# A change to a kernel

A Trainium2 kernel in raw Bass. Each change is traced through the code before it is run; then its result is given, and at the end why.

## The inputs

From the reference program:

~~~python
D_MODEL = 1024
BATCH = 1
SEQ = 2048
DEPTH = 1
DEC_BATCH = 8
DEC_SEQ = 1
PAST_LEN = 512
PAGE_SIZE = 128
PLE_DIM = 256
LRU_WIDTH = 512
LRU_BLOCKS = 8
LRU_BLOCK = LRU_WIDTH // LRU_BLOCKS
CONV_WIDTH = 4
ATT_HEADS = 4
ATT_HD = 64
ATT_WIDTH = ATT_HEADS * 2 * ATT_HD
MIX_WIDTH = LRU_WIDTH + ATT_WIDTH
IN_WIDTH = 2 * LRU_WIDTH + 3 * ATT_WIDTH
SPLITS = (LRU_WIDTH, 2 * LRU_WIDTH, 2 * LRU_WIDTH + ATT_WIDTH, 2 * LRU_WIDTH + 2 * ATT_WIDTH)
ROT_DIM = ATT_HD // 4
ROPE_THETA = 500000.0
Q_BLOCK = 128
D_FF = -(-8 * D_MODEL // (3 * 256)) * 256
NEG_INF = -1e30
kernel_name = 'hymba_rglru_diffattn_decode_step'
~~~

The reference program's inputs, by name, type and shape:

~~~text
x_prompt: float32 [1, 2048, 1024]
x_sample: float32 [8, 1, 1024]
cache_k: float32 [1, 40, 128, 4, 128]
cache_v: float32 [1, 40, 128, 4, 128]
state_conv: float32 [1, 8, 3, 512]
state_h: float32 [1, 8, 512]
page_table: int32 [8, 4]
p_prompt: float32 [1, 1, 2048, 256]
p_sample: float32 [1, 8, 1, 256]
norm_pre_mix: float32 [1, 1024]
w_in: float32 [1, 1024, 2560]
conv_w: float32 [1, 4, 512]
conv_b: float32 [1, 512]
lru_w_a: float32 [1, 8, 64, 64]
lru_b_a: float32 [1, 8, 64]
lru_w_x: float32 [1, 8, 64, 64]
lru_b_x: float32 [1, 8, 64]
lru_L: float32 [1, 512]
lambda_q1: float32 [1, 64]
lambda_k1: float32 [1, 64]
lambda_q2: float32 [1, 64]
lambda_k2: float32 [1, 64]
subln_g: float32 [1, 128]
w_out: float32 [1, 1024, 1024]
norm_post_mix: float32 [1, 1024]
norm_pre_ffn: float32 [1, 1024]
ffn_w_gate: float32 [1, 1024, 2816]
ffn_w_up: float32 [1, 1024, 2816]
ffn_w_down: float32 [1, 2816, 1024]
norm_post_ffn: float32 [1, 1024]
ple_w_gate: float32 [1, 1024, 1024]
ple_w_proj: float32 [1, 256, 1024]
ple_norm: float32 [1, 1024]
~~~

## The kernel

This version passes the check below. Parts that the changes do not touch are left out, as marked.

~~~python
from contextlib import ExitStack
import numpy as np
import concourse.bass as bass
from concourse import mybir
F32 = mybir.dt.float32
F32R = mybir.dt.float32r
I32 = mybir.dt.int32
ALU = mybir.AluOpType
ACT = mybir.ActivationFunctionType
AX = mybir.AxisListType.X
P = 128
D = 1024
SEQ = 2048
GROUP = 512
GROUPS = SEQ // GROUP
TILES = GROUP // P
NS = 8
WIDE = GROUP + NS
KD = D // P
LRU = 512
LC = LRU // P
# ... lines 22 to 37 left out
class Chain:
    def __init__(self, eng, sem, base=0):
        self.eng, self.sem, self.base, self.n = eng, sem, base, 0
    def __call__(self, instruction):
        self.n += 1
        instruction.then_inc(self.sem, 1)
        self.eng.wait_ge(self.sem, self.base + self.n)
def wait_if_any(eng, sem, count):
    if not isinstance(count, int) or count > 0:
        eng.wait_ge(sem, count)
# ... lines 48 to 51 left out
def project(nc, io, split, pool_turn, shared, ahead):
    ctx = ExitStack()
    ident, ident_r, mask, nlam, sub_gain = shared
    kk, vv, qq, k_in, v_in, q_in, held, free = ahead
    at = [first for first, _ in free]
    def sb(name, shape, dt=F32):
        size = int(np.prod(shape[1:])) * (2 if dt == mybir.dt.bfloat16 else 4)
        size += -size % 32
        n = next(n for n, (_, end) in enumerate(free) if at[n] + size <= end)
        at[n] += size
        return nc.alloc_sbuf_tensor_at(name, shape, dt, offset=at[n] - size)
    sem = lambda name: nc.alloc_semaphore(name=name)
    CH = 10
    SLOTS = 4
    RAW = 2
    AHEAD = 2
    N_CONST = 2 + LC + 4 + 4
    JOBS = 20
# ... lines 70 to 75 stand in the diff
    ORDER = [(Q, 0), (Q, 1), (Q, 2), (Q, 3), (K, 0), (V, 0), (K, 1), (V, 1), (K, 2), (V, 2), (K, 3), (V, 3)]
    def staged(i, which, t):
        return 12 * i + ORDER.index((which, t))
    def turned(i, which, t):
        return 8 * i + 4 * which + t + 1
    def stores_of_slot(n):
        return sum(STORED[m] for m in range(n % ROWS, n + 1, ROWS))
    def wait_row_free(eng, n):
        if n < ROWS:
            return
        i, which, t = USES[n - ROWS]
        if which < V and t < TILES:
            eng.wait_ge(qk_turned, turned(i, which, t))
        if STORED[n - ROWS]:
            eng.wait_ge(rows_out[n % ROWS], 16 * stores_of_slot(n - ROWS))
    with ctx:
# ... lines 92 to 99 left out
        half_sp = sb("a_half_sp", [P, LC])
        neg_half_sp = sb("a_neg_half_sp", [P, LC])
        half_b = sb("a_half_gate_b", [P, 2, LC])
# ... lines 103 to 114 stand in the diff
        xc = sb("a_xc", [P, LC, GROUP])
        gg = sb("a_gg", [P, LC, GROUP])
        ri = sb("a_ri", [P, 2, GROUP])
        u = sb("a_u", [P, GROUP])
        aa = sb("a_aa", [P, 2, GROUP])
        rec = sb("a_rec", [P, GROUP])
        igx = sb("a_igx", [P, 2, GROUP])
# ... lines 122 to 124 left out
        rows = sb("a_rows", [P, ROWS, 512])
# ... lines 126 to 128 left out
        mask_in = rows[:, 3, 0:P]
        lam_in = rows[:, 3, P:3 * P].rearrange("p (n d) -> p n d", n=4)
        lam_t = rows[:, 3, 3 * P:].rearrange("p (n d) -> p n d", n=2)
        s_xl = sb("a_s_xl", [P, LC, NS])
        s_gg = sb("a_s_gg", [P, LC, NS])
        s_conv = sb("a_s_conv", [P, LC, TAPS - 1, NS])
# ... lines 135 to 140 stand in the diff
        SB_ = banks[6]
        def turn_bank(which, t):
            return TB[1] if which == K else TB[(t + 1) % 2]
# ... lines 144 to 157 left out
        dve_chain = sem("a_dve_chain")
# ... lines 159 to 162 left out
        lo_ready = sem("a_hT_ready")
        raw_in = [sem(f"a_raw_in{n}") for n in range(RAW)]
        w_hi = sem("a_w_hi")
        w_ready = sem("a_w_ready")
# ... lines 167 to 174 stand in the diff
        tanh_ready = sem("a_tanh_ready")
        quot_ready = sem("a_quotient_ready")
        root_ready = sem("a_root_ready")
        lru_done = sem("a_lru_done")
        rows_ready = sem("a_rows_ready")
        rows_out = [sem(f"a_rows_out{n}") for n in range(ROWS)]
# ... lines 181 to 216 left out
        def chunk_used(eng, n):
            i, c = divmod(n, CH)
            last = i == GROUPS - 1
            which = (c - 4) // 2
            if c in (4, 6):
                eng.wait_ge(half_used, 2 * i + which + 1)
# ... lines 223 to 233 stand in the diff
                sp.dma_start(x[:, 2 * pair:2 * pair + 2], x_v[i, 2 * pair:2 * pair + 2].rearrange("t p d -> p t d")).then_inc(x_in[pair], 16)
            def load_w(n):
                c = n % CH
# ... lines 237 to 241 left out
            sp.dma_start(gain[:], io["norm_pre_mix"].broadcast_to([P, D])).then_inc(norm_in, 16)
            sp.dma_start(ident[:], io["ident"]).then_inc(norm_in, 16)
# ... lines 244 to 266 left out
            for i in range(GROUPS):
                last = i == GROUPS - 1
                if last:
# ... lines 270 to 272 left out
                    sp.dma_start(state_rows[:, 0:3 * LRU], io["state_conv"][0].rearrange("b j n -> b (j n)")).then_inc(small_in, 16)
                    sp.dma_start(state_rows[:, 3 * LRU:], io["state_h"][0]).then_inc(small_in, 16)
# ... lines 275 to 283 left out
            sp.dma_start(io["conv_sample"][0, :, 2], x[0:NS, 0, 0:LRU]).then_inc(small_out, 16)
            sp.wait_ge(states_out, 2)
            sp.dma_start(io["conv_prompt"][0, 0], x[0:3, 1, 0:LRU]).then_inc(small_out, 16)
            def load_k(h):
                for a in range(2):
                    sp.dma_start(kk[a * HD:a * HD + HD, h].bitcast(F32), split["kT"][h, a, :, :, 0:GROUP].rearrange("c d t -> d c t")).then_inc(k_in[h], 16)
# ... lines 290 to 300 left out
            sp.wait_ge(w_ready, CH * GROUPS)
# ... lines 302 to 314 left out
            sp.dma_start(io["h_sample"][0], x[0:NS, 0, LRU:2 * LRU]).then_inc(small_out, 16)
            sp.wait_ge(states_out, 4)
            sp.dma_start(io["h_prompt"][0, 0].rearrange("(c p) -> c p", p=P), x[0:LC, 1, LRU:LRU + P]).then_inc(small_out, 16)
        @block.gpsimd
        def _(pool):
            pool.memset(eps[:], EPS)
            pool.memset(gate_w[:], 0.0).then_inc(ready0, 1)
            for i in range(GROUPS):
                last = i == GROUPS - 1
                def store_row(which, t):
# ... lines 325 to 327 left out
                    if t < TILES:
                        pool.dma_start((None, k_v, v_v)[which][i, t], rows[:, n % ROWS]).then_inc(rows_out[n % ROWS], 16)
                    else:
                        pool.dma_start(s_rows[which], rows[0:NS, n % ROWS]).then_inc(rows_out[n % ROWS], 16)
# ... lines 332 to 339 left out
                def store_lru(g):
                    pool.wait_ge(lru_done, LC * i + g + 1)
                    pool.sem_inc(pool_turn, 1)
                    pool.dma_start(mix_v[g, :, bass.ts(i, GROUP)], lo_out[:]).then_inc(lru_out, 16)
# ... lines 344 to 361 left out
            for n in range(ROWS):
                pool.wait_ge(rows_out[n], 16 * sum(STORED[n::ROWS]))
# ... lines 364 to 367 left out
        def _(act):
            link = Chain(act, act_chain)
            def split_in(n):
# ... lines 371 to 373 left out
                nc.scalar.activation(w[:, n % SLOTS, 0], raw[:, n % RAW], ACT.Copy).then_inc(w_hi, 1)
# ... lines 375 to 400 left out
            def norm_stats(i, pair):
# ... lines 402 to 408 left out
                nc.scalar.activation(ssq[:, 2 * pair:2 * pair + 2], ssq[:, 2 * pair:2 * pair + 2], ACT.Sqrt, bias=eps[:], scale=1.0 / D).then_inc(std_ready, 1)
            def sample_stats():
                act.wait_ge(x_in[0], 16 * GROUPS)
                link(nc.scalar.activation(junk[0:NS], x[0:NS, 0], ACT.Square, accum_out=ssq[0:NS, TILES:]))
                nc.scalar.activation(ssq[0:NS, TILES:], ssq[0:NS, TILES:], ACT.Sqrt, bias=eps[0:NS], scale=1.0 / D).then_inc(std_ready, 1)
            def hi_halves(i, t):
                col, n = t * P, P if t < TILES else NS
                for half in range(2):
# ... lines 417 to 423 stand in the diff
                act.wait_ge(job_done, JOBS * i + j + 1)
                if c < 2:
                    wait_if_any(act, xc_ready, LC * i)
                    nc.scalar.activation(xpad[:, fc, 3:], job_bank(j)[:], ACT.Copy).then_inc(job_free, 1)
# ... lines 428 to 451 stand in the diff
                if which < V:
                    act.wait_ge(qk_turned, turned(i, which, t))
                    src = turn_bank(which, t)
                else:
                    src = ACC[t]
                nc.scalar.activation(stage[:, m % STAGES, :, 0], src[:].rearrange("p (h e) -> p h e", h=HEADS), ACT.Copy).then_inc(stage_hi, 1)
# ... lines 458 to 478 left out
            for i in range(GROUPS):
                last = i == GROUPS - 1
                for c in range(8):
# ... lines 482 to 490 left out
                    if c == 1 and last:
                        act.wait_ge(states_turned, 1)
                        v = TB[0][:, 0:4 * LC * NS].rearrange("p (j c b) -> p c j b", j=4, b=NS)
                        nc.scalar.activation(s_conv[:], v[:, :, 0:3], ACT.Copy)
                        nc.scalar.activation(s_h[:], v[:, :, 3], ACT.Copy).then_inc(states_ready, 1)
# ... lines 496 to 509 stand in the diff
                        nc.scalar.activation(x[0:3, 1, 0:LRU], TB[1][0:3], ACT.Copy).then_inc(states_out, 1)
                    if c == 6:
                        for t in range(1, TILES):
                            stage_first(i, Q, t)
# ... lines 514 to 518 left out
                        gates(i, c - 2)
                for t in range(TILES):
                    stage_first(i, K, t)
# ... lines 522 to 533 stand in the diff
                        sample_chain(t)
                    if t and not last:
                        hi_halves(i + 1, t - 1)
                if not last:
                    hi_halves(i + 1, 3)
            act.wait_ge(states_turned, 3)
            nc.scalar.activation(x[0:NS, 0, LRU:2 * LRU], TB[0][0:NS], ACT.Copy).then_inc(states_out, 1)
            nc.scalar.activation(x[0:LC, 1, LRU:LRU + P], banks[7][0:LC, P:2 * P], ACT.Copy).then_inc(states_out, 1)
        @block.vector
        def _(dve):
# ... lines 544 to 547 left out
            def softplus():
# ... lines 549 to 553 left out
                V_.tensor_scalar(sp_t[:, 5], sp_t[:, 2], -1.0, 1e-30, ALU.add, ALU.max).then_inc(sp_chain_a, 1)
# ... lines 555 to 567 left out
            def split_lo(n):
                dve.wait_ge(w_hi, n + 1)
                V_.tensor_tensor(w[:, n % SLOTS, 1], raw[:, n % RAW], w[:, n % SLOTS, 0].bitcast(F32), ALU.subtract).then_inc(w_ready, 1)
            def lru_head(i, g):
# ... lines 572 to 576 left out
                V_.nop().then_inc(quot_ready, 1)
            def lru_tail(i, g):
# ... lines 579 to 584 left out
                V_.nop().then_inc(lru_done, 1)
# ... lines 586 to 594 left out
                    wait_if_any(dve, tp_done, 8 * i)
                V_.scalar_tensor_tensor(hn[0:n, t % 2], x[0:n, t % TILES], rstd[0:n, t:t + 1], gain[0:n], ALU.mult, ALU.mult).then_inc(hn_ready, 1)
            def lo_halves(i, t):
# ... lines 598 to 606 stand in the diff
                for j in range(1, TAPS):
                    link(V_.scalar_tensor_tensor(xc[:, fc], xpad[:, fc, j:j + GROUP], convw[:, fc, j:j + 1], xc[:, fc], ALU.mult, ALU.add))
# ... lines 609 to 621 stand in the diff
                cos = table[:, 0:1, :].broadcast_to([n, COMP, HALF])
                sin = table[:, 1:2, :].broadcast_to([n, COMP, HALF])
                V_.tensor_tensor(rt[0:n, 0], t1, cos, ALU.mult)
# ... lines 625 to 629 left out
                V_.nop().then_inc(rows_ready, 1)
            def stage_second(i, which, t):
                m = staged(i, which, t)
                dve.wait_ge(stage_hi, m + 1)
                src = turn_bank(which, t) if which < V else ACC[t]
                V_.tensor_tensor(stage[:, m % STAGES, :, 1], src[:].rearrange("p (h e) -> p h e", h=HEADS),
                                 stage[:, m % STAGES, :, 0].bitcast(F32), ALU.subtract).then_inc(stage_lo, 1)
                if which == V:
                    V_.nop().then_inc(rows_ready, 1)
            def over(v):
# ... lines 640 to 646 stand in the diff
                    tap = s_conv[:, :, j] if j < 3 else s_xl[:]
                    link(V_.tensor_tensor(s_w[:, 0], tap, over(convw[:, :, j]), ALU.mult))
                    link(V_.tensor_tensor(s_w[:, 7], s_w[:, 7], s_w[:, 0], ALU.add))
                V_.nop().then_inc(s_xc_ready, 1)
# ... lines 651 to 658 left out
            def sample_lru(t):
                if t == 0:
# ... lines 661 to 664 left out
                    V_.nop().then_inc(s_r_ready, 1)
                if t == 1:
                    dve.wait_ge(s_chain, 1)
                    link(V_.tensor_tensor(s_w[:, 0], s_ri[:, 0], over(sp8[:]), ALU.mult))
                    V_.nop().then_inc(s_t_ready, 1)
                    link(V_.tensor_tensor(s_w[:, 8], s_ri[:, 1], s_w[:, 7], ALU.mult))
                if t == 2:
                    dve.wait_ge(s_chain, 2)
                    link(V_.tensor_scalar(s_w[:, 3], s_w[:, 1], 1.0, None, ALU.add))
                    link(V_.reciprocal(s_w[:, 4], s_w[:, 3]))
                    link(V_.tensor_tensor(s_w[:, 5], s_w[:, 1], s_w[:, 4], ALU.mult))
                    V_.nop().then_inc(s_q_ready, 1)
                    link(V_.tensor_tensor(s_w[:, 9], s_w[:, 2], s_h[:], ALU.mult))
                if t == 3:
# ... lines 679 to 685 stand in the diff
            normed(0, 0)
            normed(0, 1)
            lo_halves(0, 0)
# ... lines 689 to 696 left out
            for i in range(GROUPS):
                last = i == GROUPS - 1
                for c in range(8):
                    if c == 6:
                        stage_second(i, Q, 0)
                    split_lo(CH * i + c + AHEAD)
                    if c == 0 and i == 0:
                        softplus()
# ... lines 705 to 716 stand in the diff
                        for t in range(TILES + (last and which == Q)):
                            rotate(i, which, t)
                    if c == 6:
                        for t in range(1, TILES):
                            stage_second(i, Q, t)
                    if c in (3, 4, 5, 7):
                        lru_tail(i, min(c - 3, 3))
                    if c in (2, 3, 4, 6):
                        lru_head(i, min(c - 2, 3))
                if not last:
                    normed(i + 1, 0)
                for t in range(TILES):
                    stage_second(i, K, t)
                    if t == 0 and not last:
                        normed(i + 1, 1)
                        split_lo(CH * (i + 1))
                    if t == 0 and last:
                        rotate(i, K, TILES)
# ... lines 735 to 741 left out
                    if t and not last:
                        lo_halves(i + 1, t - 1)
                        if t < 3:
# ... lines 745 to 751 stand in the diff
            pe.wait_ge(norm_in, 32)
            def products(out, blocks, lhs, rhs, first=True, end=True):
                for k in range(blocks):
                    for n, (a, b) in enumerate(PRODUCTS):
                        ins = nc.tensor.matmul(out, lhs(k, a), rhs(k, b), start=first and k == 0 and n == 0,
                                               stop=end and k == blocks - 1 and n == 2)
                return ins
            def turn_x(i, t):
                n = P if t < TILES else NS
                pe.wait_ge(hn_ready, 4 * i + t + 1)
                for half in range(2):
                    wait_if_any(pe, lo_ready, max(8 * i + 2 * t + half - 1, 0))
                    if i and t < TILES and half:
                        pe.wait_ge(stage_lo, staged(i - 1, K, min(t + 1, 3)) + 1)
# ... lines 766 to 769 left out
            def turn_rows(i, which, t):
                n = USE[i, which, t]
                pe.wait_ge(rows_ready, n + 1)
                if which == K:
                    pe.wait_ge(stage_lo, staged(i, *((K, t - 1) if t else (Q, 3))) + 1)
                elif t >= 2:
# ... lines 776 to 781 stand in the diff
                    pe.wait_ge(states_out, 2)
                for h in range(HEADS):
                    ins = nc.tensor.transpose(turn_bank(which, t)[:, h * P:h * P + P], rows[:, n % ROWS, h * P:h * P + P], ident[:])
# ... lines 785 to 795 left out
            def feature_job(i, j, cols, half=None):
                s, f = (CH * i + j // 2) % SLOTS, j % 2
                wv = w[:, s].rearrange("p a (k n) -> p a k n", n=256)
                if j < 4:
                    if i:
                        pe.wait_ge(stage_lo, staged(i - 1, V, j) + 1)
                else:
                    pe.wait_ge(job_free, FREES * i + j - 3)
# ... lines 804 to 830 stand in the diff
            for t in range(2):
                turn_x(0, t)
            for i in range(GROUPS):
                last = i == GROUPS - 1
                near, far = slice(0, 2 * P), slice(2 * P, GROUP)
                pe.wait_ge(w_ready, CH * i + 1)
                pe.wait_ge(lo_ready, 8 * i + 4)
# ... lines 838 to 842 left out
                feature_job(i, 1, near, 1)
                pe.wait_ge(lo_ready, 8 * i + 8)
                for j in range(2):
# ... lines 846 to 853 stand in the diff
                        pe.wait_ge(small_in, 32)
                        for m in range(4 * LC):
                            ins = nc.tensor.transpose(TB[0][:, m * NS:m * NS + NS], state_rows[:, m * P:m * P + P], ident[0:NS, 0:NS])
# ... lines 857 to 864 stand in the diff
                    which, kh = (c - 4) // 2, c % 2
# ... lines 866 to 871 stand in the diff
                            gate(i, c - 2)
                        if c == 7 and t == 1 and last:
# ... lines 874 to 876 left out
                            pe.wait_ge(stage_lo, staged(i, Q, 3) + 1)
# ... lines 878 to 886 left out
                for c in (8, 9):
                    pe.wait_ge(w_ready, CH * i + c + 1)
# ... lines 889 to 906 left out
            nc.tensor.transpose(banks[7][0:LC, P:2 * P], hlast[:], ident[:]).then_inc(states_turned, 1)
def attend_first(nc, io, split, pool_turn, shared, early, cached, ahead):
# ... lines 909 to 912 left out
    at = [first for first, _ in free]
    def sb(name, shape, dt=F32):
        size = int(np.prod(shape[1:])) * (2 if dt == mybir.dt.bfloat16 else 4)
        size += -size % 32
        n = next(n for n, (_, end) in enumerate(free) if at[n] + size <= end)
        at[n] += size
        return nc.alloc_sbuf_tensor_at(name, shape, dt, offset=at[n] - size)
    sem = lambda name: nc.alloc_semaphore(name=name)
    ident, ident_r, mask, nlam, gain = shared
# ... lines 922 to 926 left out
    before = [sum(NK[:i]) for i in range(NT + 1)]
# ... lines 928 to 937 left out
    PRING, QRING, KRING, TRING = 6, 8, 4, 8
    END = NSTEP + TURN_O + 2
    FIRST = [("m", 0), ("m", 1), ("w", 0), ("w", 1)]
    with ctx:
# ... lines 942 to 958 left out
        S = [ctx.enter_context(nc.psum_tensor(f"e_S{n}", [P, 2, 512], F32)) for n in range(2)]
# ... lines 960 to 987 left out
        def _(sp):
            def load_q(i):
                g, h, t = i // 16, i // 4 % 4, i % 4
                cols = slice((4 * g + t) * P, (4 * g + t + 1) * P)
                if i >= QRING:
                    sp.wait_ge(s_done, last_of[i - QRING] + 1)
                for half in range(2):
                    sp.dma_start(qq[half * HD:half * HD + HD, i % QRING].rearrange("p a c t -> p (a c) t").bitcast(F32),
                                 split["qT"][h, :, :, :, cols].rearrange("a c d t -> d (a c) t")).then_inc(q_in[i % QRING], 16)
# ... lines 997 to 1020 left out
        def _(pool):
            for t in range(END):
                s = t - MULT
                if 0 <= s < NSTEP:
# ... lines 1025 to 1028 left out
                    part = p[:, s % PRING, 1, 0:n]
                    nc.gpsimd.tensor_scalar(part, part, coef[:, i % TRING, 1, kc:kc + 1], 1.0, ALU.mult, ALU.mult).then_inc(t2_ready, 1)
                for h in range(NH):
                    if t == last_of[4 * h + 3] + TURN_O + 1:
                        pool.wait_ge(out_ready, h + 1)
                        pool.sem_inc(pool_turn, 1)
                        pool.dma_start(out_v[h % HEADS, :, h // HEADS * GROUP:(h // HEADS + 1) * GROUP], oT[:, h % 2]).then_inc(stored[h % 2], 16)
        @block.scalar
        def _(act):
            A = nc.scalar
            for t in range(END):
                s = t - WHI
                if 0 <= s < NSTEP:
# ... lines 1042 to 1044 left out
                    A.activation(wT[:, s % 2, 0, 0:n], WT[:, 0:n], ACT.Copy).then_inc(wt_hi, 1)
                for h in range(NH):
                    if t == last_of[4 * h + 3] + TURN_O:
# ... lines 1048 to 1050 left out
                        A.activation(oT[:, h % 2], WT[:], ACT.Copy, scale=gain[:]).then_inc(out_ready, 1)
                s = t - OUT
                if 0 <= s < NSTEP and last_of[tile_of[s]] == s:
# ... lines 1054 to 1056 left out
                    A.activation(ob[:], O[:, 1], ACT.Copy).then_inc(ob_ready, 1)
# ... lines 1058 to 1206 left out
def feed(nc, io, split, sems, pool_turn, shared, early, cached, first_stored):
    ctx = ExitStack()
    sem = lambda name: sems.enter_context(nc.semaphore(name))
    ident, ident_r, mask, nlam, sub_gain = shared
    w, raw, mixA, raw_in, split_hi, split_ready = early
    pages, qb, table, table_in, pages_in, qb_in, free = cached
    CH, SLOTS, RAW, AHEAD = 84, 4, 3, 2
    PARTS = ((0, 8), (8, 16), (16, FB))
    LO = 32
# ... lines 1216 to 1219 left out
        for part, (b0, b1) in enumerate(PARTS):
# ... lines 1221 to 1252 left out
    ALL = [(i, item) for i in range(GROUPS) for item in group_items(i)]
    at = {key: n for n, key in enumerate(ALL)}
# ... lines 1255 to 1359 left out
    with ctx:
        top = [nc.sbuf_base + -nc.sbuf_base % 64]
        def sb(name, shape, dt=F32, offset=None):
            size = int(np.prod(shape[1:])) * (2 if dt == mybir.dt.bfloat16 else 4)
            if offset is None:
                offset, top[0] = top[0], top[0] + size + -size % 32
            return nc.alloc_sbuf_tensor_at(name, shape, dt, offset=offset)
# ... lines 1367 to 1373 left out
        rows = sb("c_rows", [P, TILES, D])
# ... lines 1375 to 1383 left out
        s_hT = sb("c_s_hT", [P, KD, LO + NS], F32R)
        s_pT = sb("c_s_pT", [P, 2, LO + NS], F32R)
        a_at = top[0]
        PRING, TRING = 5, 4
# ... lines 1388 to 1431 left out
        s_row = sb("c_s_row", [NS, D])
# ... lines 1433 to 1442 left out
        S = ctx.enter_context(nc.psum_tensor("b_S", [P, 2, 512], F32))
# ... lines 1444 to 1517 left out
        def source(c):
# ... lines 1519 to 1523 left out
            if c < 74:
                part, x = (0, c - 24) if c < 32 else ((1, c - 48) if c < 56 else (2, c - 68))
# ... lines 1526 to 1598 left out
        def _(sp):
# ... lines 1600 to 1646 left out
            def load_q(i):
                g, h, t = i // 16 + 1, i // 4 % 4, i % 4
                cols = slice((4 * g + t) * P, (4 * g + t + 1) * P)
# ... lines 1650 to 1737 left out
        def _(pool):
            for n, (i, item) in enumerate(ALL):
                s = valued(n)
                if s is not None:
# ... lines 1742 to 1746 left out
                    part = p[:, s % PRING, 1, 0:size(s)]
# ... lines 1748 to 1771 left out
        def _(act):
# ... lines 1773 to 1805 left out
            def hi_halves(i, name, t):
                for half in range(2):
                    wait_done(act, i, name, t, half)
                    bank = job[i, name, t, half][0]
                    A.activation(R1[:, 4 * half:4 * half + 4, 0, t * P:t * P + P], B[bank][:].rearrange("p (k t) -> p k t", k=4), ACT.Copy).then_inc(t_hi, 1)
# ... lines 1811 to 1993 left out
        def _(dve):
# ... lines 1995 to 2052 left out
            def add_rows(i, part, d, t):
                cols = slice(d * 512, d * 512 + 512)
# ... lines 2055 to 2068 left out
            def gated(i, d, t):
# ... lines 2070 to 2074 left out
                part = prow(t)[:, d * 512:d * 512 + 512]
# ... lines 2076 to 2295 left out
        def _(pe):
            T = nc.tensor
            def products(out, blocks, lhs, rhs, first=True, end=True):
                for k in range(blocks):
                    for n, (a, b) in enumerate(PRODUCTS):
                        ins = T.matmul(out, lhs(k, a), rhs(k, b), start=first and k == 0 and n == 0,
                                       stop=end and k == blocks - 1 and n == 2)
                return ins
            def sample_products(out, blocks, lhs, rhs, first=True, end=True):
                for k in range(blocks):
                    turn = [(LO + NS, 0), (NS, 1)]
                    for rows_, part in turn[::-1] if end and k == blocks - 1 else turn:
                        ins = T.matmul(out[0:rows_], lhs(k)[:, 0:rows_], rhs(k, part), start=first and k == 0 and part == 0,
                                       stop=end and k == blocks - 1 and part == 0)
                return ins
# ... lines 2311 to 2327 left out
            def turn_sample(src):
                for k in range(KD):
                    ins = T.transpose(ST[:, k * NS:k * NS + NS], src[:, k * P:k * P + P], ident[0:NS, 0:NS])
                ins.then_inc(st_done, 1)
            def turn_sample_f(b):
                pe.wait_ge(sf_ready, b + 1)
                part = b // 8
# ... lines 2335 to 2348 left out
            def sample_features(i, b):
                for which in range(2):
                    weights(i, gate_chunk(b) + which, 8)
                if b >= 2:
                    pe.wait_ge(sg_sum, b - 1)
                else:
                    pe.wait_ge(exp_done, 2 * NSTEP)
                pe.wait_ge(st_lo, S_SPLIT["hnT"])
                first = (CH * i + gate_chunk(b)) % SLOTS
                wv = w[:, first:first + 2].rearrange("p a r (k n) -> p a r k n", k=KD)
                sample_products(S[:, b % 2, 0:2 * P].rearrange("p (a n) -> p a n", a=2), KD, lambda k: s_hT[:, k],
                                lambda k, r: wv[:, :, r, k]).then_inc(sg_done, 1)
            def work(i, item):
                last, kind = i == LAST, item[0]
                if kind in ("mix0", "mix1"):
                    d, kp = (0, item[1]) if kind == "mix0" else (1, 0)
                    wv = weights(i, 4 * d + kp, 2)
# ... lines 2366 to 2379 left out
                if kind == "mix1t":
                    t = item[1]
                    if last and t == 0:
                        for kp in range(1, 4):
                            wv = weights(i, 4 + kp, 2)
                            sample_rows("mix", 0, 1, "mix", 2, lambda k: s_hT[:, 2 * kp + k], lambda k, r: wv[:, r, k], False, kp == 3)
                    for kp in range(1, 4):
                        wv = weights(i, 4 + kp, 2)
# ... lines 2388 to 2392 left out
                if kind in ("near", "far"):
                    pair = (0, 1) if kind == "near" else (2, 3)
                    cols = slice(pair[0] * P, pair[0] * P + 2 * P)
# ... lines 2396 to 2404 left out
                    for which in range(2):
                        wv = weights(i, 8 + which, 8)
# ... lines 2407 to 2419 left out
                if kind in ("gate", "up"):
# ... lines 2421 to 2436 left out
                    wv = weights(i, gate_chunk(b) + which, 8)
# ... lines 2438 to 2445 left out
                if kind == "down":
                    part, d, kp = item[1:]
                    b0, b1 = PARTS[part]
                    end = kp == (4, 4, 3)[part] - 1
                    if last and d == 0 and kp == 1:
                        turn_sample_f(b1 - 1)
                    wv = weights(i, down_chunk(part, d, kp), 2)
# ... lines 2453 to 2466 left out
                if kind == "downt":
                    t = item[1]
                    wait_bank(pe, i, "down", 2, 1, t)
                    for kp in range(3):
                        wv = weights(i, 71 + kp, 2)
# ... lines 2472 to 2477 left out
                if kind == "proj":
                    d = item[1]
                    wv = weights(i, 74 + d, 2)
# ... lines 2481 to 2498 left out
                if kind == "pg":
                    d, kp = item[1:]
                    wv = weights(i, 76 + 4 * d + kp, 2)
# ... lines 2502 to 2515 left out
                if kind == "pgt":
                    t = item[1]
                    if last and t == 0:
                        for kp in range(1, 4):
                            wv = weights(i, 80 + kp, 2)
                            sample_rows("pg", 0, 1, "x2T", 2, lambda k: s_hT[:, 2 * kp + k], lambda k, r: wv[:, r, k], False, kp == 3)
                    for kp in range(1, 4):
                        wv = weights(i, 80 + kp, 2)
# ... lines 2524 to 2528 left out
            for n, (i, item) in enumerate(ALL):
# ... lines 2530 to 2559 left out
                if s is not None:
# ... lines 2561 to 2570 left out
                    cols = size(s)
# ... lines 2572 to 2603 left out
def build(nc, io):
    with ExitStack() as sems:
# ... lines 2606 to 2608 left out
        with nc.sbuf_tensor("ident", [P, P], F32) as ident, nc.sbuf_tensor("ident_r", [P, P], F32R) as ident_r, \
                nc.sbuf_tensor("mask_r", [P, P], F32R) as mask, nc.sbuf_tensor("nlam", [P, 1], F32) as nlam, \
                nc.sbuf_tensor("sub_gain", [P, 1], F32) as sub_gain:
# ... lines 2612 to 2672 left out
    for name, shape in _OUTS:
        io[name] = nc.dram_tensor(f"out_{name}", shape, F32, kind="ExternalOutput").ap()
    for name, shape in _SCRATCH:
# ... lines 2676 to 2679 left out
~~~

## The check

Each version is built for the chip and then run in the instruction-level simulator with its race detector on. The run must end, and the outputs must be finite and agree with the reference within bounds. A version can fail by a data race, a semaphore race, a deadlock, NaN or inf, wrong values, a read of memory that it has not written, or a refusal by the build. The simulator fills memory that was never written with NaN and refuses most reads of bytes that still belong to an earlier tile. The race detector takes semaphore waits and drains, with what follows from them, as order. Queue order serves between TensorE's matmuls and transposes, except in the row-tile case below; on another engine it does not order a compute instruction's write after an earlier compute instruction's read, whatever the distance. It also counts as data races, when nothing orders them, two engines on one PSUM bank and 32-partition quadrant, reads included; two matmuls from different row tiles of one tiling mode into one bank and quadrant; and two Pool instructions in which different Q7 cores both read or both write the same 16 partitions, the cores being counted from each operand's start partition. A wait on an engine's compute instruction covers its earlier compute instructions. Most reads of SBUF or PSUM bytes last written under another tensor's name are refused, padding included.

## Change 1, to the kernel above

~~~diff
--- before.py
+++ after.py
@@ -70,6 +70,8 @@
     FREES = 16
     Q, K, V = range(3)
     ROWS, STAGES = 4, 3
+    LO = 32
+    S_CHUNKS = 4
     USES = [(i, which, t) for i in range(GROUPS) for which in range(3) for t in range(TILES + (i == GROUPS - 1))]
     USE = {u: n for n, u in enumerate(USES)}
     STORED = [not (which == Q and t < TILES) for i, which, t in USES]
@@ -103,12 +105,13 @@
         eps = sb("a_eps", [P, 1])
         rope = sb("a_rope", [P, SEQ // P, 2, HALF])
         rope_s = sb("a_rope_s", [NS, 2, HALF])
+        x_at = at[0]
         x = sb("a_x", [P, TILES, D])
         junk = sb("a_junk", [P, D], mybir.dt.bfloat16)
         ssq = sb("a_ssq", [P, TILES + 1])
         rstd = sb("a_rstd", [P, TILES + 1])
         hn = sb("a_hn", [P, 2, D])
-        hT = sb("a_hT", [P, 2, KD, WIDE], F32R)
+        hT = sb("a_hT", [P, 2, KD, GROUP], F32R)
         raw = nc.alloc_sbuf_tensor_at("a_raw", [P, RAW, 2048], F32, offset=held)
         w = nc.alloc_sbuf_tensor_at("a_w", [P, SLOTS, 2, 2048], F32R, offset=held + 16384)
         xpad = sb("a_xpad", [P, LC, TAPS - 1 + GROUP])
@@ -135,6 +138,8 @@
         s_h = sb("a_s_h", [P, LC, NS])
         s_w = sb("a_s_w", [P, 12, LC, NS])
         s_ri = sb("a_s_ri", [P, 2, LC, NS])
+        s_hT = nc.alloc_sbuf_tensor_at("a_s_hT", [P, KD, LO + NS], F32R, offset=x_at + 4 * (D + 640))
+        s_row = x[0:NS, 0]
         banks = [ctx.enter_context(nc.psum_tensor(f"a_bank{n}", [P, 512], F32)) for n in range(8)]
         TB = banks[0:2]
         ACC = banks[2:6]
@@ -167,8 +172,11 @@
         half_used = sem("a_half_used")
         job_done = sem("a_job_done")
         job_free = sem("a_job_free")
-        sjob_done = sem("a_sample_job_done")
-        sjob_free = sem("a_sample_job_free")
+        sjob_done = sem("a_sample_rows_done")
+        sjob_free = sem("a_sample_rows_taken")
+        s_cleared = sem("a_sample_hT_zeroed")
+        s_turned = sem("a_sample_rows_transposed")
+        s_copied = sem("a_sample_features_copied")
         xc_ready = sem("a_xc_ready")
         gate_done = sem("a_gate_done")
         gate_free = sem("a_gate_free")
@@ -223,11 +231,11 @@
             elif c < 4:
                 eng.wait_ge(job_done, JOBS * i + 2 * c + 2)
                 if last:
-                    eng.wait_ge(sjob_done, 2 * c + 2)
+                    eng.wait_ge(sjob_done, c + 1)
             else:
                 eng.wait_ge(job_done, JOBS * i + 8 + 4 * which + 4)
                 if last:
-                    eng.wait_ge(sjob_done, 8 + which + 1)
+                    eng.wait_ge(sjob_done, S_CHUNKS + which + 1)
         @block.sync
         def _(sp):
             def load_x(i, pair):
@@ -417,7 +425,9 @@
                     if i and t < TILES:
                         act.wait_ge(job_done, JOBS * (i - 1) + 16 + t + 1)
                     act.wait_ge(tp_done, 8 * i + 2 * t + half + 1)
-                    nc.scalar.activation(hT[:, 0, 4 * half:4 * half + 4, col:col + n],
+                    if t == TILES:
+                        act.wait_ge(s_cleared, 1)
+                    nc.scalar.activation(hT[:, 0, 4 * half:4 * half + 4, col:col + n] if t < TILES else s_hT[:, 4 * half:4 * half + 4, 0:NS],
                                          TB[half][:, 0:4 * n].rearrange("p (k t) -> p k t", k=4), ACT.Copy).then_inc(hi_ready, 1)
             def evacuate(i, c, f):
                 j, fc = 2 * c + f, (2 * c + f) % 4
@@ -428,24 +438,18 @@
                 else:
                     wait_if_any(act, lru_done, LC * i)
                     nc.scalar.activation(gg[:, fc], job_bank(j)[:], ACT.Gelu_apprx_tanh).then_inc(job_free, 1)
-            def evacuate_sample(c, f):
-                j, fc = 2 * c + f, (2 * c + f) % 4
-                act.wait_ge(sjob_done, j + 1)
-                if c < 2:
-                    nc.scalar.activation(s_xl[:, fc], SB_[:, 0:NS], ACT.Copy).then_inc(sjob_free, 1)
-                else:
-                    nc.scalar.activation(s_gg[:, fc], SB_[:, 0:NS], ACT.Gelu_apprx_tanh).then_inc(sjob_free, 1)
+            def copy_sample():
+                act.wait_ge(s_turned, 1)
+                v = TB[1][:, 0:2 * LC * NS].rearrange("p (a c b) -> p a c b", a=2, b=NS)
+                nc.scalar.activation(s_xl[:], v[:, 0], ACT.Copy).then_inc(s_copied, 1)
+                nc.scalar.activation(s_gg[:], v[:, 1], ACT.Gelu_apprx_tanh).then_inc(s_copied, 1)
             def raw_rows(i, which, t):
                 n = USE[i, which, t]
                 wait_row_free(act, n)
-                if t < TILES:
-                    act.wait_ge(job_done, JOBS * i + 8 + 4 * which + t + 1)
-                    ins = nc.scalar.activation(rows[:, n % ROWS], ACC[t][:], ACT.Copy)
-                    if which < V:
-                        ins.then_inc(job_free, 1)
-                else:
-                    act.wait_ge(sjob_done, 8 + which + 1)
-                    nc.scalar.activation(rows[0:NS, n % ROWS], SB_[0:NS], ACT.Copy).then_inc(sjob_free, 1)
+                act.wait_ge(job_done, JOBS * i + 8 + 4 * which + t + 1)
+                ins = nc.scalar.activation(rows[:, n % ROWS], ACC[t][:], ACT.Copy)
+                if which < V:
+                    ins.then_inc(job_free, 1)
             def stage_first(i, which, t):
                 m = staged(i, which, t)
                 wait_if_any(act, stage_out[m % STAGES], 16 * (m // STAGES))
@@ -496,14 +500,13 @@
                     if c < 4:
                         for f in range(2):
                             evacuate(i, c, f)
-                            if last:
-                                if c == 0 and f == 0:
-                                    hi_halves(i, TILES)
-                                evacuate_sample(c, f)
+                            if last and c == 0 and f == 0:
+                                hi_halves(i, TILES)
+                    if c == 5 and last:
+                        copy_sample()
                     if c in (5, 7):
-                        which = (c - 5) // 2
-                        for t in range(TILES + (last and which == Q)):
-                            raw_rows(i, which, t)
+                        for t in range(TILES):
+                            raw_rows(i, (c - 5) // 2, t)
                     if c == 7 and last:
                         act.wait_ge(states_turned, 2)
                         nc.scalar.activation(x[0:NS, 0, 0:LRU], TB[0][0:NS], ACT.Copy).then_inc(states_out, 1)
@@ -522,12 +525,8 @@
                     if t == 0 and not last:
                         norm_stats(i + 1, 1)
                         split_in(CH * (i + 1))
-                    if t == 0 and last:
-                        raw_rows(i, K, TILES)
                     if t == 3 and not last:
                         split_in(CH * (i + 1) + 1)
-                    if t == 3 and last:
-                        raw_rows(i, V, TILES)
                     raw_rows(i, V, t)
                     stage_first(i, V, t)
                     if last:
@@ -598,9 +597,10 @@
                 col, n = t * P, P if t < TILES else NS
                 for half in range(2):
                     dve.wait_ge(hi_ready, 8 * i + 2 * t + half + 1)
-                    dst = hT[:, :, 4 * half:4 * half + 4, col:col + n]
-                    V_.tensor_tensor(dst[:, 1], TB[half][:, 0:4 * n].rearrange("p (k t) -> p k t", k=4),
-                                     dst[:, 0].bitcast(F32), ALU.subtract).then_inc(lo_ready, 1)
+                    k = slice(4 * half, 4 * half + 4)
+                    high, low = (hT[:, 0, k, col:col + n], hT[:, 1, k, col:col + n]) if t < TILES else (s_hT[:, k, 0:NS], s_hT[:, k, LO:])
+                    V_.tensor_tensor(low, TB[half][:, 0:4 * n].rearrange("p (k t) -> p k t", k=4),
+                                     high.bitcast(F32), ALU.subtract).then_inc(lo_ready, 1)
             def convolve(i, fc):
                 dve.wait_ge(job_free, FREES * i + fc + 1)
                 link(V_.tensor_scalar(xc[:, fc], xpad[:, fc, 0:GROUP], convw[:, fc, 0:1], convb[:, fc:fc + 1], ALU.mult, ALU.add))
@@ -609,13 +609,24 @@
                 if i < GROUPS - 1:
                     link(V_.tensor_copy(xpad[:, fc, 0:3], xpad[:, fc, GROUP:GROUP + 3]))
                 V_.nop().then_inc(xc_ready, 1)
+            def take(n, dst, cols):
+                dve.wait_ge(sjob_done, n)
+                link(V_.tensor_copy(dst, SB_[LO:LO + NS, cols]))
+                link(V_.tensor_tensor(dst, dst, SB_[0:NS, cols], ALU.add))
+                V_.nop().then_inc(sjob_free, 1)
+            def take_features(c):
+                take(c + 1, s_row[:, c * 256:c * 256 + 256], slice(c % 2 * 256, c % 2 * 256 + 256))
+            def take_row(which):
+                n = USE[GROUPS - 1, which, TILES]
+                wait_row_free(dve, n)
+                take(S_CHUNKS + which + 1, rows[0:NS, n % ROWS], slice(0, LRU))
             def rotate(i, which, t):
                 m = USE[i, which, t]
                 n = P if t < TILES else NS
                 if t < TILES:
                     dve.wait_ge(job_free, FREES * i + 8 + 4 * which + t + 1)
                 else:
-                    dve.wait_ge(sjob_free, 8 + which + 1)
+                    take_row(which)
                 v = rows[0:n, m % ROWS].rearrange("p (c d) -> p c d", d=HD)
                 t1, t2 = v[:, :, 0:HALF], v[:, :, HALF:ROT]
                 table = rope[:, 4 * i + t] if t < TILES else rope_s[:]
@@ -640,7 +651,7 @@
                 return v.rearrange("p (c o) -> p c o", o=1).broadcast_to([P, LC, NS])
             def sample_conv():
                 dve.wait_ge(states_ready, 1)
-                dve.wait_ge(sjob_free, 4)
+                dve.wait_ge(s_copied, 1)
                 link(V_.tensor_tensor(s_w[:, 0], s_conv[:, :, 0], over(convw[:, :, 0]), ALU.mult))
                 link(V_.tensor_tensor(s_w[:, 7], s_w[:, 0], over(convb[:]), ALU.add))
                 for j in range(1, TAPS):
@@ -679,7 +690,7 @@
                     dve.wait_ge(s_chain, 3)
                     link(V_.tensor_tensor(s_w[:, 8], s_w[:, 8], s_w[:, 6], ALU.mult))
                     link(V_.tensor_tensor(s_w[:, 10], s_w[:, 8], s_w[:, 9], ALU.add))
-                    dve.wait_ge(sjob_free, 8)
+                    dve.wait_ge(s_copied, 2)
                     link(V_.tensor_tensor(s_w[:, 11], s_w[:, 10], s_gg[:], ALU.mult))
                     V_.nop().then_inc(small_ready, 1)
             dve.wait_ge(norm_in, 32)
@@ -705,12 +716,15 @@
                     if c == 1 and i == 0:
                         constants()
                     if c == 0 and last:
+                        V_.memset(s_hT[:].bitcast(F32), 0.0).then_inc(s_cleared, 1)
                         normed(i, TILES)
                         lo_halves(i, TILES)
                     if c < 2:
                         for f in range(2):
                             convolve(i, 2 * c + f)
-                    if c == 3 and last:
+                    if 1 <= c <= S_CHUNKS and last:
+                        take_features(c - 1)
+                    if c == 5 and last:
                         sample_conv()
                     if c in (5, 7):
                         which = (c - 5) // 2
@@ -745,7 +759,7 @@
                             normed(i + 1, t + 1)
                 if not last:
                     lo_halves(i + 1, 3)
-            dve.wait_ge(sjob_free, 11)
+            take_row(V)
             V_.nop().then_inc(rows_ready, 1)
         @block.tensor
         def _(pe):
@@ -776,6 +790,8 @@
                     pe.wait_ge(stage_lo, staged(i, Q, t - 2) + 1)
                 elif t == 1 and i == GROUPS - 1:
                     pe.wait_ge(gate_free, 2 * LC * GROUPS)
+                elif t == 0 and i == GROUPS - 1:
+                    pe.wait_ge(s_copied, 2)
                 if which == K and t >= 2 and i < GROUPS - 1:
                     pe.wait_ge(lo_ready, 8 * (i + 1) + 2 * (t - 1))
                 if i == GROUPS - 1 and (which, t) == (K, 0):
@@ -804,27 +820,38 @@
                 k0, n = (0, KD) if half is None else (half * KD // 2, KD // 2)
                 return products(job_bank(j)[:, cols], n, lambda k, a: wv[:, a, k0 + k, f * P:f * P + P],
                                 lambda k, b: hT[:, b, k0 + k, cols], half != 1, half != 0)
-            def sample_job(i, j):
-                s, f = (CH * i + j // 2) % SLOTS, j % 2
-                wv = w[:, s].rearrange("p a (k n) -> p a k n", n=256)
-                if j:
-                    pe.wait_ge(sjob_free, j)
+            def sample_products(out, wv, k0, first, end):
+                n = wv.shape[2]
+                for k in range(n):
+                    turn = [(LO + NS, 0), (NS, 1)]
+                    for rows_, part in turn[::-1] if end and k == n - 1 else turn:
+                        ins = nc.tensor.matmul(out[0:rows_], s_hT[:, k0 + k, 0:rows_], wv[:, part, k], start=first and k == 0 and part == 0,
+                                               stop=end and k == n - 1 and part == 0)
+                return ins
+            def sample_features(i, c):
+                wv = w[:, (CH * i + c) % SLOTS].rearrange("p a (k n) -> p a k n", n=256)
+                if c:
+                    wait_if_any(pe, sjob_free, c - 1)
                 else:
                     pe.wait_ge(lo_ready, 8 * GROUPS + 2)
                     pe.wait_ge(gate_free, 2 * LC * i)
-                products(SB_[:, 0:NS], KD, lambda k, a: wv[:, a, k, f * P:f * P + P],
-                         lambda k, b: hT[:, b, k, GROUP:WIDE]).then_inc(sjob_done, 1)
+                sample_products(SB_[:, c % 2 * 256:c % 2 * 256 + 256], wv, 0, True, True).then_inc(sjob_done, 1)
+            def turn_sample():
+                pe.wait_ge(sjob_free, S_CHUNKS)
+                for m in range(2 * LC):
+                    ins = nc.tensor.transpose(TB[1][:, m * NS:m * NS + NS], s_row[:, m * P:m * P + P], ident[0:NS, 0:NS])
+                ins.then_inc(s_turned, 1)
             def token_half(i, which, kh, t):
                 wv = w[:, (CH * i + 4 + 2 * which + kh) % SLOTS].rearrange("p a (k n) -> p a k n", n=512)
-                col, n = t * P, P if t < TILES else NS
-                if kh == 0:
-                    if t < TILES:
+                if t < TILES:
+                    if kh == 0:
                         pe.wait_ge(job_free, FREES * i + 8 + 4 * which + t - 3)
-                    else:
-                        pe.wait_ge(sjob_free, 8 + which)
-                out = ACC[t][:] if t < TILES else SB_[0:n]
-                ins = products(out, 4, lambda k, a: hT[:, a, 4 * kh + k, col:col + n],
-                               lambda k, b: wv[:, b, k, :], kh == 0, kh == 1)
+                    ins = products(ACC[t][:], 4, lambda k, a: hT[:, a, 4 * kh + k, t * P:t * P + P],
+                                   lambda k, b: wv[:, b, k, :], kh == 0, kh == 1)
+                else:
+                    if kh == 0:
+                        pe.wait_ge(sjob_free, S_CHUNKS + which)
+                    ins = sample_products(SB_, wv, 4 * kh, kh == 0, kh == 1)
                 if kh == 1:
                     ins.then_inc(job_done if t < TILES else sjob_done, 1)
                 return ins
@@ -846,8 +873,7 @@
                     feature_job(i, j, far).then_inc(job_done, 1)
                 if last:
                     turn_x(i, TILES)
-                    for j in range(2):
-                        sample_job(i, j)
+                    sample_features(i, 0)
                 for c in range(1, 4):
                     pe.wait_ge(w_ready, CH * i + c + 1)
                     if c == 1 and last:
@@ -857,8 +883,8 @@
                         ins.then_inc(states_turned, 1)
                     for f in range(2):
                         feature_job(i, 2 * c + f, slice(0, GROUP)).then_inc(job_done, 1)
-                        if last:
-                            sample_job(i, 2 * c + f)
+                        if last and f:
+                            sample_features(i, c)
                         if f == 0 and c >= 2:
                             gate(i, c - 2)
                 for c in range(4, 8):
@@ -866,6 +892,8 @@
                     pe.wait_ge(w_ready, CH * i + c + 1)
                     for t in range(TILES):
                         ins = token_half(i, which, kh, t)
+                        if c == 5 and t == 0 and last:
+                            turn_sample()
                         if c == 6:
                             turn_rows(i, Q, t)
                         if c < 6 and t == 1:
~~~

### Trace

1. The hunks in order.
- Constants `LO = 32`, `S_CHUNKS = 4`.
- `x_at = at[0]` before `x`; `hT` narrows from `WIDE` to `GROUP`.
- New `s_hT` [P, 8, 40] F32R placed at `x_at + 4 * (D + 640)`; `s_row = x[0:NS, 0]`.
- Semaphores renamed; new `s_cleared`, `s_turned`, `s_copied`.
- `chunk_used`: `sjob_done` counts become `c + 1` and `S_CHUNKS + which + 1`.
- `hi_halves`: the sample tile writes `s_hT[..., 0:NS]` after `s_cleared`.
- `evacuate_sample` replaced by `copy_sample` (TB[1] to `s_xl`, `s_gg`); the sample branch of `raw_rows` goes.
- ACT loop: `copy_sample` at c == 5; sample `raw_rows` calls removed (two hunks).
- `lo_halves`: the sample low part goes to `s_hT[:, k, LO:]`.
- DVE `take`, `take_features`, `take_row` read `SB_` (bank 6), write `s_row` or `rows`; `rotate` calls `take_row`.
- `sample_conv` and `sample_lru` wait on `s_copied` 1 and 2.
- DVE loop: `memset` of `s_hT` at c == 0, `take_features(c - 1)` at c = 1..4, `sample_conv` moves to c == 5; `take_row(V)` at the end.
- PE: `turn_rows` gains a `s_copied` wait; `sample_products`, `sample_features`, `turn_sample`; `token_half` sample branch; call sites.

2. Where `s_hT` lies. A row of `x` tile is 1024 × 4 = 4096 bytes. The offset is 4 × 1664 = 6656 bytes, the size 8 × 40 × 4 = 1280 bytes, so it spans bytes 6656..7935: tile 1, columns 640..959, on all 128 partitions. Other writers of `x[:, 1]` late in the last group are `x[0:3, 1, 0:LRU]` (columns 0..511) and `x[0:LC, 1, LRU:LRU + P]` (512..639); both end before column 640. Which free range `sb` gives `x` is left out; `x_at` is right only for range 0.

3. Is every read of those bytes under the writer's name? The `memset` writes all of `s_hT` under its own name before `lo_halves` and the matmuls read it. In the last group no later read of `x[:, 1, 640:960]` appears: `normed(i, TILES)` reads `x[0:n, t % TILES]`, tile 0, and the output DMAs from tile 1 read columns below 640. Columns 8..31 of `s_hT` are zero from the `memset`, so PSUM rows 8..31 are zeros.

4. Who read those bytes last before the `memset`? `x[:, 1]` of group 3 is read by DVE in `normed(3, 1)`, called at `if t == 0 and not last: normed(i + 1, 1)` with i = 2: `scalar_tensor_tensor(hn[...], x[0:n, t % TILES], ...).then_inc(hn_ready, 1)`. The `memset` is a write on the same engine and carries no wait of its own, and queue order does not order it after that read. A chain of waits must exist. `hn_ready` reaches 4·3+1+1 = 14; PE's `turn_x(3, 1)` waits `hn_ready >= 14`, its transposes feed `tp_done`; ACT's `hi_halves(3, 1)` waits `tp_done >= 27, 28` and increments `hi_ready`; DVE's `lo_halves(3, 1)`, called at i = 2, t = 2, waits `hi_ready >= 28`. That wait precedes the `memset` on the DVE queue, so the read is ordered. ACT's `norm_stats(3, 0)` read precedes its `hi_halves(3, 1)` on ACT, and a wait on an engine's compute instruction covers its earlier compute instructions. The `tp_done` increments are in lines left out.

5. `s_hT` writers and readers. ACT waits `s_cleared >= 1` before each write. DVE's write to `s_hT[:, k, 32:40]` follows `hi_ready >= 33`, which follows `s_cleared`, so the write after the `memset` is ordered. PE's `sample_features(3, 0)` waits `lo_ready >= 34`, the second half of `lo_halves(3, 4)`. No cycle: the `memset` precedes `normed(3, 4)` on DVE and needs only ACT work ahead of `hi_halves(3, TILES)`, such as `split_in(32)`.

6. Accumulation in bank 6. `sample_products` runs k = 0: 40 rows with `start`, then 8 rows; at the last k the order is reversed so `stop` falls on the 40-row matmul. Rows 0..7 hold hi·whi + hi·wlo, rows 32..39 hold lo·whi. Chunks alternate columns 0..255 and 256..511. The Trainium skill, page "PSUM — Partial Sum Buffer", states that `first_mm` clears bits and not data, so chunk 1's start leaves chunk 0's finished sums readable. The groups are sequential on PE, so values are right.

7. Is bank 6 kept to one engine at a time? `sample_features(i, c)` waits `sjob_free >= c - 1` only.
- c = 0: waits `lo_ready`, `gate_free`; increments `sjob_done` to 1.
- c = 1: `wait_if_any(pe, sjob_free, 0)` emits no wait. PE writes `SB_[0:40, 256:512]`.
- DVE at c = 1: `take_features(0)` waits `sjob_done >= 1`, then reads `SB_[32:40, 0:256]` and `SB_[0:8, 0:256]`, and only then raises `sjob_free` to 1.
The columns are disjoint, but the bank is the same and both accesses lie in quadrants 0 and 1. The same page of the Trainium skill states that a different address in the same bank and quadrant still collides, and the check counts two engines there as a race.

8. Does another wait order them? Before `sample_features(3, 1)` PE waits `w_ready >= 30 + 1 + 1 = 32`, that is `split_lo(31)`, issued in group 2. `feature_job(3, 2)` and `(3, 3)` have j < 4 and wait `stage_lo` of group 2. `small_in` comes from DMA. None of these follows `take_features(0)`. In the other direction `take_features(0)` waits `sjob_done >= 1`, which covers chunk 0's matmuls and not chunk 1's. Before it DVE runs `split_lo(33)`, waiting on ACT's `split_in(33)`, whose waits are left out; `chunk_used(29)` would wait on group 2 only. Then `convolve(3, 2)` and `convolve(3, 3)`, waiting `job_free >= 48 + 4 = 52`, which follows job 3's evacuation. Job 3 precedes `sample_features(3, 1)` directly on PE, so that wait does not cover it, and it places the DVE read just when PE writes chunk 1. The pair is unordered: a PSUM bank conflict on bank 6.

9. The same gap recurs. `sample_features(3, 2)` waits `sjob_free >= 1` while `take_features(1)` reads columns 256..511; its `w_ready >= 33` is `split_lo(32)` at c = 0. The token halves wait `sjob_free >= 4 + which`, which covers all earlier takes, so those are separated from the takes.

10. Counts. `sjob_done`: 4 features, then Q 5, K 6, V 7; `take_row` waits 5, 6, 7; `chunk_used` matches. `sjob_free`: 4 after the features, 5, 6, 7 after rows. `turn_sample` waits 4, raised at DVE c = 4; `copy_sample` and `sample_conv` follow at c = 5. No cycle shows in the printed lines.

11. Operands. `take` has one PSUM input and one SBUF input; its copy moves partitions 32..39 to 0..7, starts at quadrant boundaries. `link` orders copy before add. `s_row` overwrites `x[0:8, 0]` after `normed(3, 4)`, covered through `lo_halves(3, 4)`'s `hi_ready` wait. `turn_rows(3, Q, 0)` writes TB[1] after `s_copied >= 2`. The `memset` and `take` dtypes are F32; the Trainium skill does not say that an F32 write into an F32R tensor is refused.

12. Weighing. Names, counts and values close. The fault of steps 7 and 8 is structural: no wait joins `take_features(0)` and `sample_features(3, 1)` in either direction, so the detector should report it on any schedule, in the last group. The forecast is a data race on bank 6.

Verdict before the run: it fails with a data race (chance of passing: 6 in 100).

### Result

The version failed with a data race.

~~~text
PsumBankConflict: PSUM bank conflict (core 0): DVE READ(a_bank6) and the earlier PE WRITE(a_bank6) both use PSUM bank 6, partitions 32-63, and nothing orders them: the earlier instruction is PE instruction #2032 and engine DVE is only synchronized with PE instructions through #2016.
Prior Instruction I-4990 :  PE Matmult out=[dt.float32@a_bank6_set+256:[[512, 40], [1, 256]]] in=[dt.float32r@a_w_73_set+14080:[[16384, 128], [1, 256]], dt.float32r@a_s_hT_95_set+280:[[320, 128], [1, 40]]] start_tensor_calc=False stop_tensor_calc=True tile_size=(128, 64) tile_position=(0, 0)  update:S[a_sample_rows_done]++1
Current Instruction I-2402 : DVE TensorCopy wait:S[a_sample_rows_done]>=1 out=[dt.float32@a_x_66_set:[[4096, 8], [1, 256]]] in=[dt.float32@a_bank6_set+16384:[[512, 8], [1, 256]]]  update:S[a_dve_chain]++1
~~~

## Trying a fix

Steps 7 and 8 found this: the DVE read is `take_features(0)`'s copy from partition 32, the PE write `sample_features(3, 1)`'s 40-row matmul at column 256. Step 9's repeats share the slip. `sample_features` must wait for `c` releases, not `c - 1`.

~~~diff
--- before.py
+++ after.py
@@ -832,5 +832,5 @@
                 wv = w[:, (CH * i + c) % SLOTS].rearrange("p a (k n) -> p a k n", n=256)
                 if c:
-                    wait_if_any(pe, sjob_free, c - 1)
+                    pe.wait_ge(sjob_free, c)
                 else:
                     pe.wait_ge(lo_ready, 8 * GROUPS + 2)
~~~

Each chunk's matmuls now follow both DVE reads of the preceding chunk, and the sample token halves already wait for 4 or more. The new risk is a deadlock, but `take_features(c - 1)` needs only earlier PE work: the jobs before `sample_features(3, c)` and `sjob_done >= c`. Lines left out around `split_in` and `gates`, and a second fault that the first hid, such as reuse of the bytes of `a_s_hT`, remain the main doubts. Chance of passing: 82 in 100.

The patched version passed the check.

The pass confirms that `pe.wait_ge(sjob_free, c)` closes the fault and brings no deadlock in the check; the patched version was not run on a chip. It cures the fault and gives up the overlap of chunk c's matmuls with the take of chunk c - 1. "needs only earlier PE work" is too narrow: `split_lo`, ahead of each take on DVE, waits for ACT's `w_hi`. No other printed line needs mending.

## Why change 1 failed

Exclusion in PSUM goes by bank and 32-partition quadrant: disjoint columns of `SB_` do not separate a PE write from a DVE read. The check states this rule. Before the change, `pe.wait_ge(sjob_free, j)` held each sample job until the previous one had been evacuated.

The Trainium skill, page "PSUM — Partial Sum Buffer", says such overlap raises `PSUM_COLLISION` and mostly gives the reader wrong data. On a chip this needs the two accesses to overlap in time.

The trace in hindsight. Steps 7 and 8 decided it, and they hold. The message also settles step 8's doubt: the left-out waits of `split_in(33)` do not order the read after chunk 1. Step 9's recurrence at c = 2 is the same fault, and the new wait covers it too.

Step 2 rested on left-out lines for the free range of `x`, step 4 for the `tp_done` increments, step 10 for cycles. The patched version keeps those lines, the `memset` of step 11 and the places of the takes, so they stand in the simulator. For cycles it tests more than step 10 weighed, since its wait is one release stricter.

To carry over. When a change double-buffers by splitting one PSUM bank into column halves, check that the matmul into one half is ordered against the other engine's accesses to the other half. Exclusion goes by bank and quadrant, not by columns.
